# A change to a kernel

A Trainium2 kernel in raw Bass. Each change is traced through the code before it is run; then its result is given, and at the end why.

## The inputs

From the reference program:

~~~python
D_MODEL = 1024
BATCH = 1
SEQ = 256
DEPTH = 2
N_MIXERS = 2
N_ATTN_LAYERS = (DEPTH + 1) // 2
N_SSM_LAYERS = DEPTH // 2
HEAD_DIM = 64
N_HEADS = D_MODEL // (2 * HEAD_DIM)
Q_BLOCK = 128
REL_BUCKETS = 32
REL_MAX_DIST = 128
GROUP_CH = 16
GROUPS = D_MODEL // GROUP_CH
SSM_STATE = 64
SSM_CHUNK = 128
D_FF = 2816
FFN_RESIDUAL = 0.5
PLE_DIM = 256
N_NORMS = 8
RMS_EPS = 1e-6
NEG_INF = -1e30
DEPTH_2 = 1
N_Q_HEADS = 8
N_KV_HEADS = 2
WINDOW = 128
ATT_BLOCK = 128
N_BUCKETS = 32
MAX_DISTANCE = 128
REC_HEADS = 4
REC_KEY_DIM = 128
REC_VAL_DIM = 128
REC_CHUNK = 64
EPS = 1e-6
ATT_Q_W = N_Q_HEADS * HEAD_DIM
ATT_KV_W = N_KV_HEADS * HEAD_DIM
REC_K_W = REC_HEADS * REC_KEY_DIM
REC_V_W = REC_HEADS * REC_VAL_DIM
IN_W = ATT_Q_W + 2 * ATT_KV_W + 2 * REC_K_W + 2 * REC_V_W + 2 * D_MODEL
_drawn_inputs = setup_inputs
def setup_inputs(seed=0):
    out = dict(first_inputs(seed))
    for name, value in second_inputs(seed + 1).items():
        if name != "x":
            out[name + "_2"] = value
    return out
def setup_inputs(seed=0):
    import zlib
    import numpy as np
    out = dict(_drawn_inputs(seed))
    spreads = {}
    factors = {'ssm_lam_re': 64.0,
     'ssm_b_re': 2.856,
     'ssm_b_im': 2.865,
     'ssm_c_re': 2.846,
     'ssm_c_im': 2.875,
     'ssm_b_glu': 8.0,
     'rel_bias_2': 3.139,
     'norm_ffn1_2': 6.564,
     'norm_mix_2': 4.636,
     'attn_sinks_2': 64.0,
     'rec_norm_2': 34.198,
     'norm_ffn2_2': 6.859,
     'norm_ple_2': 64.0,
     'w_ple_gate_2': 2.921}
    for name, (base, spread) in spreads.items():
        noise = np.random.default_rng([zlib.crc32(name.encode()), seed]).standard_normal(out[name].shape)
        drawn = base * np.exp(spread * noise) if base else spread * noise
        out[name] = __import__('jax').numpy.asarray(drawn.astype(out[name].dtype))
    for name, factor in factors.items():
        out[name] = (out[name] * factor).astype(out[name].dtype)
    return out
~~~

## The kernel

This version passes the check below. Parts that the changes do not touch are left out, as marked.

~~~python
import math
from contextlib import ExitStack
import numpy as np
import concourse.bass as bass
from concourse import mybir
D = 1024
S = 256
FF = 2816
NF = FF // 128
U = 2048
HU = U // 2
NRAW = 4
NSPLIT = 4
AHEAD = 3
FILL = (1, 2)
LEAD = 18
MF = 2
AF = 2
T = 4
NC = S // T
NG = 23
NROW = 2
MAGIC = 12582912.0
TWO_PI = 6.2831850051879883
class I:
    @staticmethod
    def tensor_tensor(*a, **k):
        return lambda e: e.tensor_tensor(*a, **k)
    @staticmethod
    def tensor_scalar(*a, **k):
        return lambda e: e.tensor_scalar(*a, **k)
    @staticmethod
    def scalar_tensor_tensor(*a, **k):
        return lambda e: e.scalar_tensor_tensor(*a, **k)
    @staticmethod
    def tensor_copy(*a, **k):
        return lambda e: e.tensor_copy(*a, **k)
    @staticmethod
    def tensor_reduce(*a, **k):
        return lambda e: e.tensor_reduce(*a, **k)
    @staticmethod
    def tensor_tensor_scan(*a, **k):
        return lambda e: e.tensor_tensor_scan(*a, **k)
    @staticmethod
    def reciprocal(*a, **k):
        return lambda e: e.reciprocal(*a, **k)
    @staticmethod
    def memset(*a, **k):
        return lambda e: e.memset(*a, **k)
    @staticmethod
    def activation(*a, **k):
        return lambda e: e.activation(*a, **k)
    @staticmethod
    def matmul(*a, **k):
        return lambda e: e.matmul(*a, **k)
    @staticmethod
    def transpose(*a, **k):
        return lambda e: e.transpose(*a, **k)
class Queue:
    def __init__(self, sem):
        self.sem, self.count, self.ops, self.seen = sem, 0, [], {}
    def wait(self, *toks):
        for sem, value in toks:
            if self.seen.get(id(sem), 0) < value:
                self.seen[id(sem)] = value
                self.ops.append(lambda e, s=sem, v=value: e.wait_ge(s, v))
    def do(self, op, *toks):
        self.wait(*toks)
        self.count += 1
        self.ops.append(lambda e: op(e).then_inc(self.sem, 1))
        return (self.sem, self.count)
    def link(self, op, *toks):
        return self.do(op, *toks, (self.sem, self.count))
    def quiet(self, op):
        self.ops.append(op)
    def run(self, e):
        for op in self.ops:
            op(e)
def program(nc, w, rows, cols, pT, b1c, ssm_s, ssm_b, ssm_c, ssm_cc, oh, idn, eo, x, out, scr):
    f32, f32r, i32 = mybir.dt.float32, mybir.dt.float32r, mybir.dt.int32
    ALU, ACT, AX = mybir.AluOpType, mybir.ActivationFunctionType, mybir.AxisListType
    MUL, ADD, SUB, MAX = ALU.mult, ALU.add, ALU.subtract, ALU.max
    ctx = ExitStack()
    with ctx:
        def sb(name, shape, dt=f32):
            return ctx.enter_context(nc.sbuf_tensor(name, shape, dt))
        def sem(name):
            return ctx.enter_context(nc.semaphore(name))
# ... lines 89 to 91 left out
        X = sb("X", [128, 2, D])
        xn = sb("xn", [128, 2, D])
        xhi = sb("xhi", [128, 8, S], f32r)
        xlo = sb("xlo", [128, 8, S], f32r)
        hhi = sb("hhi", [128, 4, S], f32r)
        hlo = sb("hlo", [128, 4, S], f32r)
        wk = sb("wk", [128, 4 * S])
        sg = wk[:, 0:2 * S].rearrange("p (f t) -> p f t", f=2)
        hf = wk[:, 2 * S:4 * S].rearrange("p (f t) -> p f t", f=2)
# ... lines 101 to 104 left out
        idt = sb("idt", [128, 128])
        b1t = sb("b1t", [128, 1024 // 4])
        ct = sb("ct", [128, 32])
        SW = 21248
        SC = sb("SC", [128, SW])
        PS = ctx.enter_context(nc.psum_tensor("PS", [128, 8, 512], f32))
        V, A, G, PE, SP = (Queue(sem(n)) for n in ("s_dve", "s_act", "s_pool", "s_pe", "s_sp"))
# ... lines 112 to 115 left out
        def load(dst, src, *toks, q=SP, **kw):
            s = sem(f"s_ld{small[0]}")
            small[0] += 1
            q.wait(*toks)
            q.quiet(lambda e: e.dma_start(dst, src, **kw).then_inc(s, 16))
            return (s, 16)
        n_units = w.shape[0]
        n_half = 2 * n_units
        lo_tok = {}
        pe_done = {}
        loaded = [0]
        split_n = [0]
        def load_unit(u):
            slot = u % NRAW
            if u >= NRAW:
                SP.wait(lo_tok[2 * (u - NRAW) + 1])
            SP.quiet(lambda e: e.dma_start(raw[:, slot, :], w[u]).then_inc(s_raw[slot], 16))
        def split(v):
            u, half, slot = v // 2, v % 2, v % NSPLIT
            src = raw[:, u % NRAW, half * HU:(half + 1) * HU]
            hi, lo = whi[:, slot, :], wlo[:, slot, :]
            there = (s_raw[u % NRAW], 16 * (u // NRAW + 1))
            free = [pe_done[v - NSPLIT]] if v >= NSPLIT else []
            t = A.do(I.activation(hi, src, ACT.Copy), there, *free)
            lo_tok[v] = V.do(I.tensor_tensor(lo, src, hi.bitcast(f32), SUB), t)
            if half and u + NRAW < n_units:
                load_unit(u + NRAW)
        def use(v, now=True):
            while split_n[0] <= min(v + AHEAD, n_half - 1) and (split_n[0] < NSPLIT or split_n[0] - NSPLIT in pe_done):
                split(split_n[0])
                split_n[0] += 1
            if now:
                PE.wait(lo_tok[v])
            return whi[:, v % NSPLIT, :], wlo[:, v % NSPLIT, :]
        vn = [0]
        def next_half(now=True):
            v = vn[0]
            vn[0] += 1
            return (v, *use(v, now))
        def mm(o, l, r, start, stop):
            PE.quiet(I.matmul(o, l, r, start=start, stop=stop))
        def mm_t(o, l, r, start, stop):
            return PE.do(I.matmul(o, l, r, start=start, stop=stop))
        bf = [[] for _ in range(8)]
        fillers = []
        def fill(n=1):
            while n and fillers:
                g = fillers.pop(0)
                if next(g, g) is not g:
                    fillers.append(g)
                    n -= 1
        def drain():
            while fillers:
                fill()
# ... lines 170 to 172 left out
        def load_row(i):
            slot = i % NROW
            if i >= NROW:
                SP.wait(g_free[i - NROW])
            SP.quiet(lambda e: e.dma_start(gr[:, slot, :], rows[g_order[i]:g_order[i] + 1, :].to_broadcast([128, D]))
                     .then_inc(s_g[slot], 16))
        def row():
            i = gn[0]
            gn[0] += 1
            return gr[:, i % NROW, :], (s_g[i % NROW], 16 * (i // NROW + 1)), i
        def row_done(i, tok):
            g_free[i] = tok
            if held:
                held.append(i)
            elif i + NROW < NG:
                load_row(i + NROW)
        held = []
        stc = [0]
        def stat(n=1):
            stc[0] += n
            assert stc[0] <= 640
            return st[:, stc[0] - n:stc[0]]
        t_x = [load(X[:, h, :], x[0, 128 * h:128 * h + 128, :]) for h in range(2)]
        t_id = load(idt[:, :], idn)
# ... lines 197 to 207 left out
        def rstd(ss, n, width, tok):
            ms, r = stat(n), stat(n)
            t = G.do(I.tensor_scalar(ms, ss, 1.0 / width, 1e-6, MUL, ADD), *tok)
            t = G.do(I.tensor_tensor(r, ms, mh[:, 0:n], ALU.pow), t, t_mh)
            return r, t
# ... lines 213 to 215 left out
        xT_tok = []
        def transposed(h, banks, xt_in):
            for kq in range(2):
                b = banks[kq]
                PE.wait(*bf[b], t_id, xt_in)
                for i in range(4):
                    o, a = PS[:, b, 128 * i:128 * i + 128], xn[:, h, 128 * (4 * kq + i):128 * (4 * kq + i) + 128]
# ... lines 223 to 234 left out
        h_free = [[] for _ in range(4)]
        sg_free = [[], []]
        hf_free = [[], []]
        TRB = ((4, 5), (6, 7))
        def settle(src=None, w=1.0, post=True, hook=None, banks=TRB, make=None):
            if src and post:
                g1, tg1, gi1 = row()
# ... lines 242 to 244 left out
            def wk_free():
                return jt or [*sg_free[0], *sg_free[1], *hf_free[0], *hf_free[1]]
            def half(h):
# ... lines 248 to 283 left out
                yield
                (make or transposed)(h, banks[h], t)
            halves = [half(0), half(1)]
            for i, h in enumerate((0, 0, 1, 0, 1, 0, 1, 1)):
                next(halves[h], None)
                if i == 4 and hook:
                    hook()
            for f in range(2):
                sg_free[f] = hf_free[f] = list(jt)
        def flat(b):
            return PS[:, b:b + 2, :].rearrange("p a n -> p (a n)")
        def ybank(toks, base=0):
            return lambda h: (flat(base + 2 * h), [toks[h]], (base + 2 * h, base + 2 * h + 1))
        def as_run(parts, base=0, by=((), ())):
            toks = []
            for h in range(2):
                PE.wait(*by[h])
                for v, hi, lo, ahi, alo, first, last in parts:
                    PE.wait(lo_tok[v])
                    l_hi, l_lo = ahi[:, 128 * h:128 * h + 128], alo[:, 128 * h:128 * h + 128]
                    for i, (l, r) in enumerate(((l_hi, hi), (l_hi, lo), (l_lo, hi))):
                        for c in range(2):
                            o = PS[:, base + 2 * h + c, :]
                            args = (o, l, r[:, 512 * c:512 * c + 512], first and i == 0, last and i == 2)
                            if i == 2 and c == 1:
                                t = mm_t(*args)
                            else:
                                mm(*args)
                    if h:
                        pe_done[v] = t
                toks.append(t)
            return toks
        def linear_as(ahi, alo, kts, base=0, toks=(), head=1, tail=1, by_half=False,
                      ktoks=lambda k: (), n_fill=1):
            for b in range(base, base + 4):
                PE.wait(*bf[b])
            groups = [list(range(head))] + [[k] for k in range(head, kts - tail)] + [list(range(kts - tail, kts))]
            for ks in filter(None, groups):
                parts = []
                for k in ks:
                    v, hi, lo = next_half(len(ks) == 1)
                    parts.append((v, hi, lo, *(a[k] if isinstance(a, list) else a[:, k, :] for a in (ahi, alo)), k == 0, k == kts - 1))
                    PE.wait(*ktoks(k))
                if by_half and len(ks) > 1:
                    t = as_run(parts, base, (toks[:2], toks[2:]))
                else:
                    PE.wait(*toks)
                    t = as_run(parts, base)
                fill(n_fill)
            return t
        def ws_mm(o, hi, lo, c=slice(0, S)):
            hi, lo = (a.rearrange("p (k n) -> p k n", k=8) for a in (hi, lo))
            for k in range(8):
                mm(o, hi[:, k, :], xhi[:, k, c], k == 0, False)
                mm(o, hi[:, k, :], xlo[:, k, c], False, False)
                if k < 7:
                    mm(o, lo[:, k, :], xhi[:, k, c], False, False)
            return mm_t(o, lo[:, 7, :], xhi[:, 7, c], False, True)
        def ws_half(o):
            v, hi, lo = next_half()
            pe_done[v] = ws_mm(o, hi, lo)
            fill(FILL[0])
            return pe_done[v]
        def ffn():
            h_tok = {}
            def up(f):
                b = 4 + f % 3
                PE.wait(*bf[b], *xT_tok)
                ws_half(PS[:, b, 0:S])
                t = ws_half(PS[:, b, S:2 * S])
                ts = A.do(I.activation(sg[:, f % 2, :], PS[:, b, 0:S], ACT.Silu), t, *sg_free[f % 2])
                tm = V.do(I.tensor_tensor(hf[:, f % 2, :], PS[:, b, S:2 * S], sg[:, f % 2, :], MUL),
                          ts, *hf_free[f % 2])
                bf[b] = [tm]
                sg_free[f % 2] = [tm]
                th = A.do(I.activation(hhi[:, f % 4, :], hf[:, f % 2, :], ACT.Copy), tm, *h_free[f % 4])
                tl = V.do(I.tensor_tensor(hlo[:, f % 4, :], hf[:, f % 2, :], hhi[:, f % 4, :].bitcast(f32), SUB), th)
                hf_free[f % 2] = [tl]
                h_tok[f] = tl
            def down(j):
                last = j == NF // 2 - 1
                parts = []
                for f in (2 * j, 2 * j + 1):
                    v, hi, lo = next_half(not last)
                    if f == 0:
                        for b in range(4):
                            PE.wait(*bf[b])
                    PE.wait(h_tok[f])
                    parts.append((v, hi, lo, hhi[:, f % 4, :], hlo[:, f % 4, :], f == 0, f == NF - 1))
                    if not last:
                        h_free[f % 4] = [as_run(parts)[1]]
                        parts = []
                        fill(FILL[1])
                if last:
                    t = as_run(parts)
                    h_free[2 * j % 4] = h_free[(2 * j + 1) % 4] = [t[1]]
                    return t
            for j in range(NF // 2):
                up(2 * j)
                up(2 * j + 1)
                if j == NF // 2 - 1:
                    xT_free[:] = [pe_done[vn[0] - 1]]
                if j:
                    down(j - 1)
            return down(NF // 2 - 1)
        def ple_start(layer):
            pr = SC[:, 2 * D:2 * D + 2 * S].rearrange("p (k t) -> p k t", k=2)
            tp = load(pr, pT[layer], *sc_free)
            ta = A.do(I.activation(phi[:, 0:2, :], pr, ACT.Copy), tp, *p_free)
            t_p[:] = [V.do(I.tensor_tensor(plo[:, 0:2, :], pr, phi[:, 0:2, :].bitcast(f32), SUB), ta)]
        t_p = []
        def ple(y, w, post, normed, last=None):
            prj = SC[:, 0:2 * D].rearrange("p (h n) -> p h n", h=2)
            tpj = linear_as(phi, plo, 2, base=4, toks=t_p, head=2, tail=0)
            p_free[:] = [tpj[1]]
            tc = []
            def keep():
                for h in range(2):
                    tc.append(A.do(I.activation(prj[:, h, :], flat(4 + 2 * h), ACT.Copy), tpj[h], *sc_free))
                    bf[4 + 2 * h] = bf[5 + 2 * h] = [tc[h]]
            settle(y, w, post, hook=keep, banks=((0, 1), (2, 3)))
            t = linear_as(xhi, xlo, 8, base=4, toks=xT_tok, head=4, tail=2, by_half=True)
            xT_free[:] = [t[1]]
            m_tok = []
            for h in range(2):
                ts = A.do(I.activation(xn[:, h, :], flat(4 + 2 * h), ACT.Sigmoid), t[h], *xn_free[h])
                bf[4 + 2 * h] = bf[5 + 2 * h] = [ts]
                m_tok.append(V.do(I.tensor_tensor(prj[:, h, :], prj[:, h, :], xn[:, h, :], MUL), ts, tc[h]))
                xn_free[h] = [m_tok[h]]
            settle(lambda h: (prj[:, h, :], [m_tok[h]], ()), 1.0, normed, make=last)
            sc_free.extend([xt[0], xt[1]])
        sc_free = []
        p_free = []
        class Cut:
            def __init__(self, at=0):
                self.at = at
            def __call__(self, n):
                self.at += n
                assert self.at <= SW, self.at
                return SC[:, self.at - n:self.at]
        def in128(a):
            return a.rearrange("p (b t) -> p b t", t=128)
        def turned(a):
            return in128(a)[:, :, ::-1]
        bias = {}
        def bias_load(k, at, nh):
            cut = Cut(at)
            tab, vec, ohs = cut(16), cut(384), cut(384)
            bias[k] = (tab, vec, ohs, load(tab[0:32, 0:nh], b1c_tab[k], *sc_free), load(ohs[0:32, :], oh, *sc_free))
        def bias_tiles(k, big, nh, hole):
            tab, vec, ohs, t1, t2 = bias[k]
            big = big.rearrange("p (h k) -> p h k", h=nh)
            PE.wait(*bf[7], t1, t2)
            t = mm_t(PS[0:nh, 7, 0:384], tab[0:32, 0:nh], ohs[0:32, :], True, True)
            t = V.do(I.tensor_copy(vec[0:nh, :], PS[0:nh, 7, 0:384]), t, *sc_free)
            bf[7] = [t]
            tm = [V.do(I.memset(vec[0:nh, a:b], -1e30), t) for a, b in hole]
            ts = load(scr[k, 0:nh, :], vec[0:nh, :], t, *tm)
            toks = []
            base = scr.offset + k * 16 * 384
            for a, o, n in ((0, 0, 256), (256, 128, 128)):
                src = bass.AP(tensor=scr.tensor, offset=base + o, ap=[[1, 128], [384, nh], [1, n]])
                toks.append(load(big[:, :, a:a + n], src, ts, *sc_free))
            bias[k] = (big, toks)
        b1c_tab = [ssm_s[0][0:32, :], ssm_s[0][32:64, 0:8]]
        def diff_attention():
# ... lines 450 to 457 left out
            tg8 = V.do(I.tensor_scalar(g8, b1t[:, 0:128], 0.8, None, MUL), t_b1)
            t = linear_as(xhi, xlo, 8, toks=xT_tok, head=4, by_half=True)
            for h in range(2):
                tvv = A.do(I.activation(vv[:, h, :], flat(2 * h), ACT.Copy), t[h], *sc_free)
                bf[2 * h] = bf[2 * h + 1] = [tvv]
            lam, le = stat(4), stat(2)
            lv, lp = hf[:, 0, :], hf[:, 1, 0:128]
            tl = load(lv, ssm_s[2].to_broadcast([128, 256]))
            t1 = V.do(I.tensor_tensor(lp[:, 0:64], lv[:, 0:64], lv[:, 64:128], MUL), tl)
            t2 = V.do(I.tensor_tensor(lp[:, 64:128], lv[:, 128:192], lv[:, 192:256], MUL), tl)
            tl = V.do(I.tensor_reduce(lam[:, 0:2], lp.rearrange("p (a b) -> p a b", a=2), AX.X, ADD), t1, t2)
            hf_free[0] = hf_free[1] = [tl]
            tl = A.do(I.activation(le, lam[:, 0:2], ACT.Exp), tl)
            tl = V.do(I.tensor_tensor(lam[:, 2:3], le[:, 0:1], le[:, 1:2], SUB), tl)
            t_lamv = V.do(I.tensor_scalar(lam[:, 3:4], lam[:, 2:3], 0.2, None, ADD), tl)
# ... lines 473 to 478 left out
            def heads(i):
# ... lines 480 to 482 left out
                for h in range(i, 8, 2):
# ... lines 484 to 516 left out
                    yield
                    PE.wait(*bf[bo], *ta, t_id)
                    for c in range(3):
                        t = PE.do(I.transpose(PS[:, bo, 128 * c:128 * c + 128], at[:, 128 * c:128 * c + 128], idt[:, :]))
# ... lines 521 to 567 left out
            def there(k):
                if k == 6:
                    drain()
                return [t_o[k]]
# ... lines 572 to 598 left out
        def ssm_places():
            cut = Cut()
            wl = cut(32 * 2 * 128).rearrange("p (i k n) -> p i k n", i=32, k=2)
            kb_at = cut.at
            kb = cut(32 * T * 32).rearrange("p (i v n) -> p i v n", i=32, v=T)
            c_at = cut.at
            cst = cut(2 * 32 * T * 32).rearrange("p (k i v n) -> p k i v n", k=2, i=32, v=T)
            aT = cut(128).rearrange("p (a i k) -> p a i k", a=2, k=2)
            dsk = aT_d = cut(32)
            small_at = cut.at
            return dict(cut=cut, wl=wl, kb=kb, cst=cst, aT=aT, kb_at=kb_at, c_at=c_at, dsk=dsk, small_at=small_at)
# ... lines 610 to 623 left out
            def turns(o, f):
                ts(o, f, MAGIC, MAGIC, ADD, SUB)
                return tt(o, f, o, SUB)
# ... lines 627 to 666 left out
        def ssm_prep():
# ... lines 668 to 681 left out
            def bc(a):
                return a[:, :, None].to_broadcast([128, 32, 16])
# ... lines 684 to 696 left out
            def spread(q, op, o, place, *toks):
                for k in range(2):
                    for g in range(2):
                        r = slice(64 * g, 64 * g + 64)
                        t = q.do(op(cst[r, k, :, place, 16 * g:16 * g + 16], o[k][r]), *toks)
                return t
# ... lines 703 to 716 left out
            for g in range(2):
                P = slice(16 * g, 16 * g + 16)
# ... lines 719 to 741 left out
            for i in range(0, 32, 2):
                PE.wait(*bf[7], t_w, t_id)
                for n in range(4):
                    l = wst[:, n % 2, i + n // 2, :, :].rearrange("p s n -> p (s n)")
# ... lines 746 to 763 left out
        t_uS = [[], []]
        def by_place(h, banks, tx):
            b = banks[0]
            PE.wait(*bf[b], *bf[b + 1], t_id, tx)
            for i in range(8):
                t = PE.do(I.transpose(PS[:, b + i // 4, 128 * (i % 4):128 * (i % 4) + 128], xn[:, h, 128 * i:128 * i + 128], idt[:, :]))
# ... lines 770 to 781 left out
        def s5():
# ... lines 783 to 844 left out
            for m in range(2):
# ... lines 846 to 856 left out
                bf[4 + 2 * m] = bf[5 + 2 * m] = [ta]
                f = slice(4 * m, 4 * m + 4)
                ta = A.do(I.activation(xhi[:, f, :], yg[:, f, :], ACT.Copy), ta, *xT_free)
                tv = V.do(I.tensor_tensor(xlo[:, f, :], yg[:, f, :], xhi[:, f, :].bitcast(f32), SUB), ta, *xT_free)
                xT_tok.append(tv)
                if m == 0:
                    t_y0 = t
# ... lines 864 to 866 left out
            for i in lent:
                load_row(i + NROW)
            sg_free[0] = sg_free[1] = [*chain.done[0], *chain.done[1]]
            zb = [cut(2 * D).rearrange("p (h n) -> p h n", h=2)]
            g1, tg1, gi1 = row()
            g2, tg2, gi2 = row()
            t = linear_as(xhi, xlo, 8, ktoks=lambda k: [xT_tok[k // 4]])
            z1 = zb[0]
            for h in range(2):
                tz1 = V.link(I.tensor_tensor(z1[:, h, :], flat(2 * h), g1, ADD), t[h], tg1)
                bf[2 * h] = bf[2 * h + 1] = [tz1]
            row_done(gi1, tz1)
            t = linear_as(xhi, xlo, 8, toks=xT_tok, base=4, tail=2)
            xT_free[:] = [t[1]]
            m_tok = []
# ... lines 882 to 891 left out
        def mixers():
# ... lines 893 to 899 left out
            sgr = h4(S)
            ii = cut(2 * 512).rearrange("p (h n) -> p h n", h=2)
            bq = cut(4 * S)
            aT = cut(S)
            aq = h4(S)
            ak = cut(S)
            av = cut(2 * 128).rearrange("p (h n) -> p h n", h=2)
            sc, pr, aTT = (cut(768).rearrange("p (i n) -> p i n", i=2) for _ in range(3))
            both = cut.at
            stt = cut(7 * 512).rearrange("p (c n) -> p c n", c=7)
            khT = cut(2 * 512).rearrange("p (h n) -> p h n", h=2)
            sgm = Cut(both)(8 * 512).rearrange("p (j m t) -> p j m t", j=8, m=2)
            qq, kh = (xn[:, m, :].rearrange("p (h t) -> p h t", h=4) for m in range(2))
            d0, d1 = wk[:, :], flat4(pp[1])
            lb = stat(16)
            c5 = lambda a: a.rearrange("p h (c t) -> p (h c) t", t=32)
            tt = lambda o, a, b, op, *k: V.do(I.tensor_tensor(o, a, b, op), *k)
            ts = lambda o, a, s1, s2, o1, o2, *k: V.do(I.tensor_scalar(o, a, s1, s2, o1, o2), *k)
            p0, p1 = ct[:, 0:4], ct[:, 4:8]
            t = tt(lb[:, 0:4], p0, p1, MAX, t_ct)
            t1 = tt(lb[:, 4:8], p0, lb[:, 0:4], SUB, t)
            t2 = tt(lb[:, 8:12], p1, lb[:, 0:4], SUB, t)
            t = A.do(I.activation(lb[:, 4:12], lb[:, 4:12], ACT.Exp), t1, t2)
            t = tt(lb[:, 8:12], lb[:, 8:12], lb[:, 4:8], ADD, t)
            t = V.do(I.reciprocal(lb[:, 8:12], lb[:, 8:12]), t)
            t = tt(lb[:, 0:4], lb[:, 4:8], lb[:, 8:12], MUL, t)
            t_lb = ts(lb[:, 12:16], lb[:, 0:4], -1.0, 1.0, MUL, ADD, t)
            t_zero = V.do(I.memset(s_eo[:, 63:64], 0.0))
            def pair_ws():
                b = 4 + pair_ws.n % 2
                pair_ws.n += 1
                PE.wait(*bf[b], *xT_tok)
                ws_half(PS[:, b, 0:S])
                return b, ws_half(PS[:, b, S:2 * S])
            pair_ws.n = 0
            two = lambda b: PS[:, b, :].rearrange("p (h t) -> p h t", h=2)
            xnf = [*xn_free[0], *xn_free[1]]
            t_f = []
            for j in range(2):
                b, t = pair_ws()
                t = A.do(I.activation(fq[:, 2 * j:2 * j + 2, :], two(b), ACT.Sigmoid), t, *sc_free)
                bf[b] = [t]
                for h in (2 * j, 2 * j + 1):
                    t1 = ts(fq[:, h, :], fq[:, h, :], lb[:, 12 + h:13 + h], lb[:, h:h + 1], MUL, ADD, t, t_lb)
                    t_f += [t1, ts(kq[:, h, :], fq[:, h, :], -1.0, 1.0, MUL, ADD, t1)]
            t_q = []
            for j in range(2):
                b, t = pair_ws()
                t1 = A.do(I.activation(qq[:, 2 * j:2 * j + 2, :], two(b), ACT.Copy), t, *xnf)
                t_q += [A.do(I.activation(gg[:, 2 * j:2 * j + 2, :], two(b), ACT.Copy), t, *sc_free), t1]
                bf[b] = [t_q[-2]]
            zero = s_eo[:, 63:64]
            PE.wait(*bf[3], t_eo, *t_f, t_zero)
            mm(PS[:, 3, 0:S], zero.to_broadcast([128, 128]), fq[:, 0, :], True, True)
            A3 = PS[:, 3, 0:S].rearrange("p (g t) -> p g t", t=32)
            done = {}
            def scans():
                d5 = lambda a: a.rearrange("p (g t) -> p g t", t=32)
                f5 = c5(fq)
                wkf = [*sg_free[0], *sg_free[1], *hf_free[0], *hf_free[1]]
                t1 = V.do(I.tensor_copy(d0, flat4(fq)), *t_f, *wkf)
                t1 = V.do(I.memset(d5(d0)[:, :, 0:1], 0.0), t1)
                yield
                t2 = V.do(I.memset(d1, 0.0), *sc_free)
                t2 = V.do(I.tensor_copy(d5(d1)[:, :, 0:1], f5[:, :, 0:1]), t2, *t_f)
                yield
                t_B = V.do(I.tensor_tensor_scan(bq, d0, d1, 0.0, MUL, ADD), t1, t2)
                yield
                t3 = V.do(I.tensor_copy(d5(d0)[:, :, 0:31], f5[:, :, 1:32]), t_B)
                t3 = V.do(I.memset(d5(d0)[:, :, 31:32], 0.0), t3)
                yield
# ... lines 971 to 975 left out
                for f in range(2):
                    sg_free[f] = hf_free[f] = [t_K]
                yield
                done["K"] = tt(khf, khf, flat4(kq), MUL, t_K)
# ... lines 980 to 983 left out
            def intra():
                free = [[], [done["d"]]]
                tg = t_q
                for s in range(31, -1, -1):
                    i = s % 2
                    n = 32 - s
                    P = c5(pp[i])
# ... lines 991 to 995 left out
                    for k in range(4):
                        r = pp[i].rearrange("p h (g c t) -> p (h g) c t", g=2, c=4)[:, :, k, s:32]
                        o = A3[32 * k:32 * k + 32, :, s:32]
                        l = s_eo[:, 31 - s:63 - s]
                        t = PE.do(I.matmul(o, l, r, start=False, stop=True, skip_group_check=True))
                    free[i] = [t]
                    yield
                done["A"], done["P"] = t, tp
            def states():
                for h in range(2):
                    PE.wait(*bf[h], done["K"], t_id)
                    for i in range(4):
                        o, a = PS[:, h, 128 * i:128 * i + 128], kh[:, i, 128 * h:128 * h + 128]
                        t = PE.do(I.transpose(o, a, idt[:, :]))
                    t_kT = A.do(I.activation(khT[:, h, :], PS[:, h, :], ACT.Copy), t, *sc_free)
                    bf[h] = [t_kT]
                    yield
                done["kh"] = t
                t_s = None
                for c in range(7):
                    b = c % 2
                    rows_ = slice(32 * (c % 4), 32 * (c % 4) + 32)
                    PE.wait(*bf[b], t_kT, t_i)
                    for h in range(4):
                        f = slice(128 * h, 128 * h + 128)
                        t = mm_t(PS[:, b, f], khT[rows_, c // 4, f], ii[rows_, c // 4, f], True, True)
                    yield
                    if c == 0:
                        t_s = [A.do(I.activation(stt[:, 0, :], PS[:, b, :], ACT.Copy), t, *sc_free)]
                    else:
                        prev, t_s = t_s, []
                        for h in range(4):
                            f = slice(128 * h, 128 * h + 128)
                            t_s.append(V.do(I.scalar_tensor_tensor(stt[:, c, f], stt[:, c - 1, f], fin[:, 8 * h + c:8 * h + c + 1],
                                                                   PS[:, b, f], MUL, ADD), t, done["F"], *prev, *sc_free))
                    bf[b] = list(t_s)
                    yield
                b5 = bq.rearrange("p (h c t) -> p h c t", h=4, c=8)
                for hb in range(2):
                    PE.wait(*bf[hb], done["B"], *t_s)
                    mm(PS[:, hb, :], zero.to_broadcast([128, 128]), khT[:, 0, :], True, True)
                    for k in range(4):
                        c = 4 * hb + k
                        if c == 0:
                            continue
                        for h in range(4):
                            f = slice(128 * h, 128 * h + 128)
                            t = PE.do(I.matmul(PS[32 * k:32 * k + 32, hb, f], b5[:, h, c, :], stt[:, c - 1, f],
                                               start=False, stop=True, skip_group_check=True))
                    yield
                done["S"] = t
            def sliding():
# ... lines 1048 to 1050 left out
                for j in range(4):
# ... lines 1052 to 1077 left out
                    yield
                    PE.wait(*tp, t_id)
                    for i in range(2):
                        for c in range(3):
# ... lines 1082 to 1097 left out
                    yield
                    ta = A.do(I.activation(hhi[:, j, :], PS[:, 2, 0:S], ACT.Copy), t, *h_free[j])
                    tv = V.do(I.tensor_tensor(hlo[:, j, :], PS[:, 2, 0:S], hhi[:, j, :].bitcast(f32), SUB), ta, *h_free[j])
                    bf[2] = [tv]
                    yield
                done["att"] = tv
            def outputs():
                t_a = V.do(I.tensor_copy(aT, PS[:, 3, 0:S]), done["A"], *sc_free)
# ... lines 1106 to 1110 left out
                for hb in range(2):
                    PE.wait(t_a, done["S"])
                    for k in range(4):
                        r_ = slice(32 * k, 32 * k + 32)
                        for h in range(4):
                            f = slice(128 * h, 128 * h + 128)
                            t = PE.do(I.matmul(PS[r_, hb, f], a5[r_, h, hb, :], ii[r_, hb, f], start=False, stop=True,
                                               skip_group_check=True))
                    yield
                    for h in range(4):
                        f = slice(128 * h, 128 * h + 128)
                        tsr.append(A.do(I.activation(xr[:, hb, f], PS[:, hb, f], ACT.Square, accum_out=ssr[:, 4 * hb + h:4 * hb + h + 1]),
                                        t, done["kh"], done["K"], done["B"]))
# ... lines 1124 to 1127 left out
                for hb in range(2):
                    for h in range(4):
                        f = slice(128 * h, 128 * h + 128)
                        tn = V.do(I.tensor_scalar(xr[:, hb, f], PS[:, hb, f], rr[:, 4 * hb + h:4 * hb + h + 1], None, MUL), t)
                    yield
                    PE.wait(tn)
                    for h in range(4):
                        o, a = PS[:, hb, 128 * h:128 * h + 128], xr[:, hb, 128 * h:128 * h + 128]
                        t5 = PE.do(I.transpose(o, a, idt[:, :]))
                    xn_free[0] = xn_free[1] = [t5, done["B"], done["K"], done["kh"]]
                    yield
                    p = PS[:, hb, :].rearrange("p (h t) -> p h t", h=4)
                    f = slice(128 * hb, 128 * hb + 128)
                    t6 = V.do(I.scalar_tensor_tensor(rec[:, :, f], p, ct[:, 8:9], sgr[:, :, f], MUL, MUL), t5, t_rg, done["P"])
                    bf[hb] = [t6]
# ... lines 1143 to 1145 left out
            fin = stat(32)
            def recurrence():
                yield from scans()
                yield from intra()
            fillers.append(recurrence())
            t_aq = []
            for j in range(2):
                b, t = pair_ws()
                t_aq.append(A.do(I.activation(turned(flat4(aq[:, 2 * j:2 * j + 2, :])), in128(PS[:, b, :]), ACT.Copy), t, *sc_free))
                bf[b] = [t_aq[-1]]
                fill(MF)
            b = 4 + pair_ws.n % 2
            pair_ws.n += 1
            PE.wait(*bf[b])
            t = ws_half(PS[:, b, 0:S])
            t_ak = A.do(I.activation(ak, PS[:, b, 0:S], ACT.Copy), t, *sc_free)
            bf[b] = [t_ak]
            b = 4 + pair_ws.n % 2
            pair_ws.n += 1
            PE.wait(*bf[b])
            v, hi, lo = next_half()
            for h in range(2):
                o = PS[:, b, 128 * h:128 * h + 128]
                for k in range(8):
                    f = slice(128 * k, 128 * k + 128)
                    l_hi, l_lo = (a[:, k, 128 * h:128 * h + 128] for a in (xhi, xlo))
                    mm(o, l_hi, hi[:, f], k == 0, False)
                    mm(o, l_hi, lo[:, f], False, False)
                    t = mm_t(o, l_lo, hi[:, f], False, k == 7)
            pe_done[v] = t
            t_av = A.do(I.activation(av, PS[:, b, 0:S].rearrange("p (h n) -> p h n", h=2), ACT.Copy), t, *sc_free)
            bf[b] = [t_av]
            fill(MF)
            PE.wait(*bf[0], *bf[1])
            for c in range(4):
                v, hi, lo = next_half()
                for k in range(2):
                    kt = 2 * c + k
                    for h in range(2):
                        l_hi, l_lo = (a[:, kt, 128 * h:128 * h + 128] for a in (xhi, xlo))
                        f = slice(512 * k, 512 * k + 512)
                        mm(PS[:, h, :], l_hi, hi[:, f], kt == 0, False)
                        mm(PS[:, h, :], l_hi, lo[:, f], False, False)
                        t = mm_t(PS[:, h, :], l_lo, hi[:, f], False, kt == 7)
                pe_done[v] = t
                fill(MF)
            for h in range(2):
                t_i = A.do(I.activation(ii[:, h, :], PS[:, h, :], ACT.Copy), t, *sc_free)
                bf[h] = [t_i]
            def later():
                yield from states()
                while "A" not in done:
                    yield
                yield from outputs()
            while "B" not in done:
                fill()
            fillers.append(sliding())
            first = later()
            fillers.append(first)
            for j in range(2):
                b, t = pair_ws()
                t_rg = A.do(I.activation(sgr[:, 2 * j:2 * j + 2, :], two(b), ACT.Sigmoid), t, *sc_free)
                bf[b] = [t_rg]
                fill(MF)
            while "S" not in done:
                fill()
            t_sg = []
            for j in range(8):
                b, t = pair_ws()
                t_sg.append(A.do(I.activation(sgm[:, j, :, :], two(b), ACT.Sigmoid), t, done["S"]))
                bf[b] = [t_sg[-1]]
                fill(MF)
            drain()
            xT_free[:] = [t]
            ta = A.do(I.activation(xhi[:, 0:4, :], gg, ACT.Copy), done["rec"], *xT_free)
            t_rec = V.do(I.tensor_tensor(xlo[:, 0:4, :], gg, xhi[:, 0:4, :].bitcast(f32), SUB), ta, *xT_free)
            xT_tok.clear()
            k4 = lambda a: a.rearrange("p (m k n) -> p m k n", m=2, k=4)
            place = [(xhi[:, 4 + j, :], xlo[:, 4 + j, :]) for j in range(4)] + [(phi[:, j, :], plo[:, j, :]) for j in range(2)]
            place += [(xhi[:, j, :], xlo[:, j, :]) for j in range(2)]
            last = []
            for j in range(8):
                v, hi, lo = next_half()
                b = 4 + j % 4
                PE.wait(*bf[b], done["att"])
                for m, (ahi, alo) in enumerate(((hhi, hlo), (xhi, xlo))):
                    o = PS[:, b, S * m:S * m + S]
                    if m:
                        PE.wait(t_rec)
                    for k in range(4):
                        mm(o, k4(hi)[:, m, k, :], ahi[:, k, :], k == 0, False)
                        mm(o, k4(hi)[:, m, k, :], alo[:, k, :], False, False)
                        t = mm_t(o, k4(lo)[:, m, k, :], ahi[:, k, :], False, k == 3)
                pe_done[v] = t
                t1 = tt(sgm[:, j, :, :], two(b), sgm[:, j, :, :], MUL, t, t_sg[j])
                bf[b] = [t1]
                last.append(tt(sgm[:, j, 0, :], sgm[:, j, 0, :], sgm[:, j, 1, :], ADD, t1))
                if j < 6:
                    ta = A.do(I.activation(place[j][0], sgm[:, j, 0, :], ACT.Copy), last[j], *xT_free, *p_free)
                    xT_tok.append(V.do(I.tensor_tensor(place[j][1], sgm[:, j, 0, :], place[j][0].bitcast(f32), SUB), ta))
            for j in (6, 7):
                ta = A.do(I.activation(place[j][0], sgm[:, j, 0, :], ACT.Copy), last[j], t)
                xT_tok.append(V.do(I.tensor_tensor(place[j][1], sgm[:, j, 0, :], place[j][0].bitcast(f32), SUB), ta))
            for f in range(4):
                h_free[f] = [t]
            t = linear_as([p[0] for p in place], [p[1] for p in place], 8, tail=2, ktoks=lambda k: [xT_tok[k]])
            xT_free[:] = p_free[:] = [t[1]]
            sc_free[:] = [xT_tok[-1]]
            return t
        b1snk = sb("snkt", [128, 8])
# ... lines 1256 to 1258 left out
        for layer in range(2):
# ... lines 1260 to 1268 left out
            if layer == 0:
                t = diff_attention()
                settle(ybank(t, 4), banks=((0, 1), (2, 3)))
            else:
                s5()
# ... lines 1274 to 1279 left out
        s_eo = sb("eo_t", [128, 64])
        t_eo = load(s_eo[:, 0:63], eo)
        bias_load(1, SW - 784, 8)
        t = ffn()
        bias_tiles(1, SC[:, 0:8 * 384], 8, [(0, 128), (256, 384)])
        settle(ybank(t), 0.5, False)
        t = mixers()
        settle(ybank(t), 1.0, False)
        ple_start(2)
        t = ffn()
        def store(h, banks, t):
            SP.wait(t)
            SP.quiet(lambda e: e.dma_start(out[0, 128 * h:128 * h + 128, :], xn[:, h, :]).then_inc(s_out, 16))
        ple(ybank(t), 0.5, False, False, last=store)
        SP.wait((s_out, 32))
        assert vn[0] == n_half and gn[0] == NG, (vn, n_half, gn)
        block = ctx.enter_context(nc.Block())
        block.sync(SP.run)
        block.gpsimd(G.run)
        block.scalar(A.run)
        block.vector(V.run)
        block.tensor(PE.run)
def pack(i):
    units = []
    def ws(*tiles):
        units.append(np.concatenate([t.reshape(8, 128, 128).transpose(1, 0, 2).reshape(128, HU) for t in tiles], 1))
    def rows_(m, n=1024):
        per = U // n
        k = m.reshape(-1, per, 128, n)
        for j in range(k.shape[0]):
            units.append(k[j].transpose(1, 0, 2).reshape(128, U))
    def ffn(w_in, w_out):
        down = w_out.reshape(NF // 2, 256, D)
        for j in range(NF // 2):
            for f in (2 * j, 2 * j + 1):
                ws(w_in[:, 128 * f:128 * f + 128], w_in[:, FF + 128 * f:FF + 128 * f + 128])
            if j:
                rows_(down[j - 1])
        rows_(down[NF // 2 - 1])
    for l in range(2):
        ffn(i["ffn_w_in"][l, 0], i["ffn_w_out"][l, 0])
        if l == 0:
            qkv = i["attn_w_qkv"][0]
            rows_(qkv[:, 2 * D:])
            for h in range(8):
                ws(qkv[:, 128 * h:128 * h + 128], qkv[:, D + 128 * h:D + 128 * h + 128])
            rows_(i["attn_w_o"][0])
        else:
            rows_(i["ssm_w_glu"][0][:, 0:D])
            rows_(i["ssm_w_glu"][0][:, D:])
        ffn(i["ffn_w_in"][l, 1], i["ffn_w_out"][l, 1])
        rows_(i["ple_w_proj"][l])
        rows_(i["ple_w_gate"][l])
    ffn(i["w_ffn1_in_2"][0], i["w_ffn1_out_2"][0])
    w = i["w_in_2"][0]
    aq, ak, av, rq, rf, ri, rg, ga, gb = np.split(w, np.cumsum([512, 128, 128, 512, 512, 512, 512, 1024]), axis=1)
    cut = lambda m, j: m[:, 128 * j:128 * j + 128]
    for m in (rf, rq):
        for j in range(2):
            ws(cut(m, 2 * j), cut(m, 2 * j + 1))
    head = lambda h: aq[:, 64 * h:64 * h + 64]
    for j in range(2):
        ws(*(np.concatenate([head(n), head(n + 4)], 1) for n in (2 * j, 2 * j + 1)))
    ws(ak, av)
    rows_(ri, 512)
    for j in range(2):
        ws(cut(rg, 2 * j), cut(rg, 2 * j + 1))
    for j in range(8):
        ws(cut(ga, j), cut(gb, j))
    wa = i["w_att_proj_2"][0].reshape(8, 64, D)
    wa = np.concatenate([wa[h] for n in range(4) for h in (n, n + 4)], 0)
    pairs = [np.concatenate([cut(wa, j), cut(i["w_rec_proj_2"][0], j)], 0) for j in range(8)]
    for j in range(4):
        ws(pairs[2 * j], pairs[2 * j + 1])
    rows_(i["w_out_2"][0])
    ffn(i["w_ffn2_in_2"][0], i["w_ffn2_out_2"][0])
    rows_(i["w_ple_proj_2"][0])
    rows_(i["w_ple_gate_2"][0])
    return np.stack(units)
def bucket_rows():
    n = np.maximum(255 - np.arange(384), 0)
    nf = np.maximum(n, 1).astype(np.float32)
    large = 16 + (np.log(nf / np.float32(16)) / np.float32(math.log(8)) * np.float32(16)).astype(np.int32)
    b = np.where(n < 16, n, np.minimum(large, 31))
    return (np.arange(32)[:, None] == b[None, :]).astype(np.float32)
def layout(i):
    i = {k: np.asarray(v) for k, v in i.items()}
    c = np.ascontiguousarray
    g = i["norm_g"]
    rows = [g[0, j] for j in range(8)] + [g[1, 0], g[1, 1], g[1, 2], i["ssm_b_glu"][0, :D], i["ssm_b_glu"][0, D:]]
    rows += [g[1, j] for j in range(3, 8)]
    rows += [i[n][0] for n in ("norm_ffn1_2", "norm_mix_2", "norm_ffn2_2", "norm_ple_2")] + [i["norm_final_2"]]
    rows = np.stack(rows)
    assert rows.shape[0] == NG
    cols = np.zeros((128, 32), np.float32)
    cols[:, 0:4] = i["lb_param_2"][0].reshape(4, 128).T
    cols[:, 4:8] = i["lb_param_2"][1].reshape(4, 128).T
    cols[:, 8] = i["rec_norm_2"][0]
    b1c = np.zeros((128, 256), np.float32)
    b1c[:, 0:128] = i["attn_subln_g"][0][None, :]
    pT = np.stack([m[0].T.reshape(2, 128, S).transpose(1, 0, 2) for m in (i["p"][0], i["p"][1], i["p_2"][0])])
    tab = np.zeros((64, 16), np.float32)
    tab[0:32] = i["rel_bias"]
    tab[32:64, 0:8] = i["rel_bias_2"]
    st = lambda a: a.reshape(32, 2, 64).transpose(1, 2, 0).reshape(128, 32)
    ldt = np.repeat(i["ssm_log_dt"][0].reshape(32, 2).T, 64, axis=0)
    dsk = np.zeros((128, 32), np.float32)
    dsk[:, :] = np.tile(i["ssm_d"][0].reshape(32, 32).T, (4, 1))
    par = np.stack([st(i["ssm_lam_re"][0]), st(i["ssm_lam_im"][0]), ldt, dsk])
    def own(a):
        return a.reshape(32, 2, 64, 16).transpose(1, 2, 0, 3).reshape(128, 32, 16)
    def padded(a):
        o = np.zeros((2, 64, 32, 2, 16), np.float32)
        for k in range(2):
            o[k, :, :, k, :] = a.reshape(32, 2, 64, 16)[:, k].transpose(1, 0, 2)
        return o.reshape(128, 32, 32)
    sb_ = np.stack([own(i[n][0]) for n in ("ssm_b_re", "ssm_b_im")])
    ct_ = [i[n][0].transpose(0, 2, 1) for n in ("ssm_c_re", "ssm_c_im")]
    sc_ = np.stack([padded(a) for a in ct_])
    scc = np.stack([own(a) for a in ct_])
    eo = np.zeros((128, 63), np.float32)
    eo[:, 31] = 1.0
    return {
        "w": pack(i), "rows": rows, "cols": cols, "pT": c(pT), "b1c": b1c, "tab": tab, "par": c(par),
        "lam": c(i["attn_lam"][0].reshape(1, 256)), "snk": c(i["attn_sinks_2"][0].reshape(1, 8)),
        "sb": sb_, "sc": sc_, "scc": scc, "oh": bucket_rows(),
        "idn": np.eye(128, dtype=np.float32), "eo": eo, "x": c(i["x"]),
    }
def kernel(**inputs):
    import concourse.bacc as bacc
    from concourse.bass_utils import run_bass_kernel_spmd
    a = layout(inputs)
    nc = bacc.Bacc("TRN2", target_bir_lowering=False, num_devices=1)
    d = {k: nc.dram_tensor("in_" + k, v.shape, mybir.dt.float32, kind="ExternalInput").ap() for k, v in a.items()}
    out = nc.dram_tensor("out_0", (1, S, D), mybir.dt.float32, kind="ExternalOutput").ap()
    scr = nc.dram_tensor("scratch", (2, 16, 384), mybir.dt.float32).ap()
    program(nc, d["w"], d["rows"], d["cols"], d["pT"], d["b1c"], (d["tab"], d["par"], d["lam"], d["snk"]),
            d["sb"], d["sc"], d["scc"], d["oh"], d["idn"], d["eo"], d["x"], out, scr)
    r = run_bass_kernel_spmd(nc, [{"in_" + k: v for k, v in a.items()}], core_ids=[0])
    return r.results[0]["out_0"]
~~~

## The check

Each version is built for the chip and then run in the instruction-level simulator with its race detector on. The run must end, and the outputs must be finite and agree with the reference within bounds. A version can fail by a data race, a semaphore race, a deadlock, NaN or inf, wrong values, a read of memory that it has not written, or a refusal by the build. The simulator fills memory that was never written with NaN and refuses most reads of bytes that still belong to an earlier tile. The race detector takes semaphore waits and drains, with what follows from them, as order. Queue order serves between TensorE's matmuls and transposes, except in the row-tile case below; on another engine it does not order a compute instruction's write after an earlier compute instruction's read, whatever the distance. It also counts as data races, when nothing orders them, two engines on one PSUM bank and 32-partition quadrant, reads included; two matmuls from different row tiles of one tiling mode into one bank and quadrant; and two Pool instructions in which different Q7 cores both read or both write the same 16 partitions, the cores being counted from each operand's start partition. A wait on an engine's compute instruction covers its earlier compute instructions. Most reads of SBUF or PSUM bytes last written under another tensor's name are refused, padding included.

## Change 1, to the kernel above

~~~diff
--- before.py
+++ after.py
@@ -344,8 +344,44 @@
             pe_done[v] = ws_mm(o, hi, lo)
             fill(FILL[0])
             return pe_done[v]
+        def as_512(banks):
+            parts = [next_half(False) for _ in range(4)]
+            toks = []
+            for h in range(2):
+                PE.wait(*bf[banks[h]], *xT_tok[2 * h:2 * h + 2])
+                for c, (v, hi, lo) in enumerate(parts):
+                    PE.wait(lo_tok[v])
+                    for k in range(2):
+                        l_hi, l_lo = (a[:, 2 * c + k, 128 * h:128 * h + 128] for a in (xhi, xlo))
+                        f = slice(512 * k, 512 * k + 512)
+                        o = PS[:, banks[h], :]
+                        mm(o, l_hi, hi[:, f], c == k == 0, False)
+                        mm(o, l_hi, lo[:, f], False, False)
+                        t = mm_t(o, l_lo, hi[:, f], False, c == 3 and k == 1)
+                    if h:
+                        pe_done[v] = t
+                toks.append(t)
+            return toks
         def ffn():
             h_tok = {}
+            t = as_512((4, 5))
+            t_h = []
+            for h in range(2):
+                ts = A.do(I.activation(sg[:, h, :], PS[:, 4 + h, 0:S], ACT.Silu), t[h], *sg_free[h])
+                t_h.append(V.do(I.tensor_tensor(hf[:, h, :], PS[:, 4 + h, S:2 * S], sg[:, h, :], MUL), ts, *hf_free[h]))
+                bf[4 + h] = sg_free[h] = [t_h[h]]
+            def turn():
+                PE.wait(*bf[7], t_id)
+                for h in range(2):
+                    PE.wait(t_h[h])
+                    for f in range(2):
+                        t = PE.do(I.transpose(PS[:, 7, S * f + 128 * h:S * f + 128 * h + 128], hf[:, h, 128 * f:128 * f + 128], idt[:, :]))
+                    hf_free[h] = [t]
+                p = PS[:, 7, :].rearrange("p (f t) -> p f t", f=2)
+                th = A.do(I.activation(hhi[:, 0:2, :], p, ACT.Copy), t, *h_free[0], *h_free[1])
+                tl = V.do(I.tensor_tensor(hlo[:, 0:2, :], p, hhi[:, 0:2, :].bitcast(f32), SUB), th)
+                bf[7] = [tl]
+                h_tok[0] = h_tok[1] = tl
             def up(f):
                 b = 4 + f % 3
                 PE.wait(*bf[b], *xT_tok)
@@ -378,13 +414,14 @@
                     t = as_run(parts)
                     h_free[2 * j % 4] = h_free[(2 * j + 1) % 4] = [t[1]]
                     return t
-            for j in range(NF // 2):
+            for j in range(1, NF // 2):
                 up(2 * j)
+                if j == 1:
+                    turn()
                 up(2 * j + 1)
                 if j == NF // 2 - 1:
                     xT_free[:] = [pe_done[vn[0] - 1]]
-                if j:
-                    down(j - 1)
+                down(j - 1)
             return down(NF // 2 - 1)
         def ple_start(layer):
             pr = SC[:, 2 * D:2 * D + 2 * S].rearrange("p (k t) -> p k t", k=2)
@@ -934,6 +971,10 @@
             pair_ws.n = 0
             two = lambda b: PS[:, b, :].rearrange("p (h t) -> p h t", h=2)
             xnf = [*xn_free[0], *xn_free[1]]
+            t = as_512((0, 1))
+            for h in range(2):
+                t_i = A.do(I.activation(ii[:, h, :], PS[:, h, :], ACT.Copy), t[h], *sc_free)
+                bf[h] = [t_i]
             t_f = []
             for j in range(2):
                 b, t = pair_ws()
@@ -1176,22 +1217,6 @@
             t_av = A.do(I.activation(av, PS[:, b, 0:S].rearrange("p (h n) -> p h n", h=2), ACT.Copy), t, *sc_free)
             bf[b] = [t_av]
             fill(MF)
-            PE.wait(*bf[0], *bf[1])
-            for c in range(4):
-                v, hi, lo = next_half()
-                for k in range(2):
-                    kt = 2 * c + k
-                    for h in range(2):
-                        l_hi, l_lo = (a[:, kt, 128 * h:128 * h + 128] for a in (xhi, xlo))
-                        f = slice(512 * k, 512 * k + 512)
-                        mm(PS[:, h, :], l_hi, hi[:, f], kt == 0, False)
-                        mm(PS[:, h, :], l_hi, lo[:, f], False, False)
-                        t = mm_t(PS[:, h, :], l_lo, hi[:, f], False, kt == 7)
-                pe_done[v] = t
-                fill(MF)
-            for h in range(2):
-                t_i = A.do(I.activation(ii[:, h, :], PS[:, h, :], ACT.Copy), t, *sc_free)
-                bf[h] = [t_i]
             def later():
                 yield from states()
                 while "A" not in done:
@@ -1310,11 +1335,11 @@
             units.append(k[j].transpose(1, 0, 2).reshape(128, U))
     def ffn(w_in, w_out):
         down = w_out.reshape(NF // 2, 256, D)
-        for j in range(NF // 2):
+        rows_(np.concatenate([w_in[:, 0:256], w_in[:, FF:FF + 256]], 1), 512)
+        for j in range(1, NF // 2):
             for f in (2 * j, 2 * j + 1):
                 ws(w_in[:, 128 * f:128 * f + 128], w_in[:, FF + 128 * f:FF + 128 * f + 128])
-            if j:
-                rows_(down[j - 1])
+            rows_(down[j - 1])
         rows_(down[NF // 2 - 1])
     for l in range(2):
         ffn(i["ffn_w_in"][l, 0], i["ffn_w_out"][l, 0])
@@ -1334,6 +1359,7 @@
     w = i["w_in_2"][0]
     aq, ak, av, rq, rf, ri, rg, ga, gb = np.split(w, np.cumsum([512, 128, 128, 512, 512, 512, 512, 1024]), axis=1)
     cut = lambda m, j: m[:, 128 * j:128 * j + 128]
+    rows_(ri, 512)
     for m in (rf, rq):
         for j in range(2):
             ws(cut(m, 2 * j), cut(m, 2 * j + 1))
@@ -1341,7 +1367,6 @@
     for j in range(2):
         ws(*(np.concatenate([head(n), head(n + 4)], 1) for n in (2 * j, 2 * j + 1)))
     ws(ak, av)
-    rows_(ri, 512)
     for j in range(2):
         ws(cut(rg, 2 * j), cut(rg, 2 * j + 1))
     for j in range(8):
~~~

### Trace

**Step 1. The diff by hunk.**
- `as_512(banks)` is new. It takes four weight halves and writes two PSUM banks of [128, 512] with tokens on partitions. It reads `xhi`/`xlo`, waits on `bf`, `xT_tok` and `lo_tok`, and sets `pe_done`.
- The head of `ffn()` runs `as_512((4, 5))`, a Silu into `sg[:, h, :]` and a product into `hf[:, h, :]`. The nested `turn()` transposes `hf` into bank 7 and fills `hhi`/`hlo` slots 0 and 1.
- The `ffn` loop starts at j = 1, with `turn()` between `up(2)` and `up(3)`.
- `mixers` runs `as_512((0, 1))` at its start and writes `ii`. The old block for `ii`, with its `fill(MF)` calls, is removed.
- `pack` writes the first 256+256 columns of `w_in` as two row units, and `ri` moves ahead of `rf`.

**Step 2. Do the weight units match?** `rows_(..., 512)` has `per` = 4, and 1024 rows make 2 units of 4 k-tiles × 512, so 4 halves of 2 k-tiles each. The old j = 0 pass used 2 `ws` units, also 4 halves. `as_512` reads `hi[:, f]` with f = 512k and k-tile 2c + k, for c = 0..3. In `mixers`, `ri` keeps 2 units and moves to the front in both pack and code. `vn[0] == n_half` is kept.

**Step 3. Are all four splits issued before `PE.wait(lo_tok[v])`?** In the first ffn, v = 0: `use(0)` splits halves 0..3, since `split_n < NSPLIT`. Then `use(1)` wants half 4, needs `0 in pe_done`, and stops. `lo_tok[0..3]` exist. At a later start v0, half v0+3 needs `pe_done[v0-1]`, which the previous consumer has recorded by then. `pe_done[v]` is set in the h = 1 pass, the last read of the half. No key is missing and no slot wait is circular.

**Step 4. Banks of `as_512`.** For h = 0 the group opens with start at c = k = 0 in bank 4 and closes at c = 3, k = 1; `c == k == 0` means both are zero. h = 1 uses bank 5, so no two groups share a bank. Each output is 512 fp32, one full bank. `PE.wait(*bf[banks[h]], ...)` guards reuse. `xT_tok[2 * h:2 * h + 2]` matches the existing `toks[:2], toks[2:]` split; the append lines in `transposed` are left out, so the order of the tokens rests on that use.

**Step 5. First results.** `ts` waits `t[h]` and reads bank 4+h columns 0:256. The product on VectorE waits `ts`, reads columns 256:512 and writes `hf[:, h, :]`. `hf[:, 0, :]` holds tokens 0..127 × features 0..255, and `hf[:, 1, :]` tokens 128..255. Both slots of `hf` are now live until `turn` has read them. `hf_free[0]` and `hf_free[1]` are not touched here; only `bf[4 + h] = sg_free[h] = [t_h[h]]` is set.

**Step 6. Is `hf` read before it is reused?** The loop runs `up(2)` first, and only then `turn()`. In `up(2)`, f % 2 = 0 and b = 4 + 2 = 6:
- PE: two `ws_half` into bank 6, ending in token t.
- ACT: `sg[:, 0, :]` is written after t and `sg_free[0]` = `t_h[0]`.
- VectorE: `I.tensor_tensor(hf[:, f % 2, :], ...)` writes `hf[:, 0, :]`, waiting `ts` and `*hf_free[0]`.

At that moment `hf_free[0]` still holds its value from before `ffn`'s head, because `hf_free[h] = [t]` is set only inside `turn()`, which has not been called. So this write carries no wait on any transpose.

Next on the PE queue come `turn`'s transposes, reading `hf[:, 0, 128 * f:128 * f + 128]`. Their waits are `*bf[7], t_id` and `t_h[0]`. `t_h[0]` is the earlier product.

**Step 7. Does anything else order the two?** The direction write-then-read would need PE to wait `up(2)`'s `tm`. `bf[6] = [tm]`, but the next PE use of bank 6 is f = 5. Any filler in `up(2)`'s two `ws_half` calls is emitted before `ts` and `tm`, so it cannot carry that token. `bf[7]` was last set before this `tm` too. The other direction would need VectorE to wait the transposes; `tm` waits `ts`, and `ts` waits t, the last matmul of bank 6, which precedes the transposes on PE. The engines are independent processors that meet only at semaphores, as the Trainium skill (Architecture) states. After t, PE goes on to the transposes of `hf[:, 0, :]` while ACT runs Silu and VectorE overwrites the same bytes. Nothing orders them, in the first ffn and in each of the six.

In time, PE may well read the old data first, since the Silu lies between; the values might then be right. The race detector goes by waits, and no wait exists. Were the write to land first, features of block f = 2 would be transposed as tokens, a wrong value.

**Step 8. `hf[:, 1, :]`.** `up(3)` comes after `turn()`, and `hf_free[1] = [t]` then names the h = 1 transposes. That slot is ordered. `turn` also overwrites `hf_free[0]`, which `up(2)` had set to its `tl`. `up(4)` then waits only a PE token, but `down(0)` has PE wait `h_tok[0]`, `turn`'s later VectorE token, before `up(4)`'s matmuls. That later reuse closes.

**Step 9. The rest of `turn`.** Four fp32 transposes fill bank 7 at 256f + 128h, giving [feature, token] with f major, which `p` reads back. The Copy and the subtraction use bank 7 one after the other through `th`, each with one PSUM input. `hhi` slots 0 and 1 wait `h_free`. Bank 7 in `ssm_prep` is guarded by `bf[7]`; whether that code yields before setting it is in lines left out.

**Step 10. `mixers`.** `ii` is written after `*sc_free`, as before. `states` waits `t_i`, the h = 1 copy, and an ACT wait covers the earlier copy. Banks 0 and 1 are guarded by `bf[0]`, `bf[1]`. The lost fills are not replaced one for one, but the unchanged `while "B" not in done: fill()` still guarantees `done["B"]` before `later()` is queued, and later fills and `drain()` take the remaining steps.

**Step 11. Weighing.** Build, counts, banks and deadlock checks close. The one fault is certain in the wait structure: `up(2)` on VectorE writes `hf[:, 0, :]` while PE's `turn` transposes read it, with no semaphore path either way. It is met in the very first ffn, before any output. Wrong values are only possible, by timing, so a data race is the expected first report.

Verdict before the run: it fails with a data race (chance of passing: 4 in 100).

### Result

The version failed with a data race.

~~~text
RaceCondition: Single-core race (core 0)
WRITE(wk) without proper synchronization with prior op READ(wk) which is PE instruction #113, but this WRITE is only synchronized with PE instructions through #112.
Prior Instruction I-7009 :  PE Matmult out=[dt.float32@PS_set+3584:[[4096, 128], [1, 128]]] in=[dt.float32@idt_set:[[128, 128], [1, 128]], dt.float32@wk_set+512:[[1024, 128], [1, 128]]] start_tensor_calc=True stop_tensor_calc=True is_transpose=True tile_size=(128, 128) tile_position=(0, 0)  update:S[s_pe]++1
Current Instruction I-3315 : DVE TensorTensor wait:S[s_act]>=18 out=[dt.float32@wk_set+512:[[1024, 128], [1, 256]]] in=[dt.float32@PS_set+3328:[[4096, 128], [1, 256]], dt.float32@wk_set:[[1024, 128], [1, 256]]] op=AluOpType.mult  update:S[s_dve]++1
~~~

## Trying a fix

Step 6 found it: `wk_set+512` is `hf[:, 0, :]`, PE #113 is `turn`'s first transpose into bank 7, and #112 ends `up(2)`'s matmuls into bank 6. `up(2)`'s product must wait for the transposes; emitting `turn` between those matmuls and that product supplies the token through `hf_free[0]`.

~~~diff
--- before.py
+++ after.py
@@ -388,4 +388,6 @@
                 ws_half(PS[:, b, 0:S])
                 t = ws_half(PS[:, b, S:2 * S])
+                if f == 2:
+                    turn()
                 ts = A.do(I.activation(sg[:, f % 2, :], PS[:, b, 0:S], ACT.Silu), t, *sg_free[f % 2])
                 tm = V.do(I.tensor_tensor(hf[:, f % 2, :], PS[:, b, S:2 * S], sg[:, f % 2, :], MUL),
@@ -417,6 +419,4 @@
             for j in range(1, NF // 2):
                 up(2 * j)
-                if j == 1:
-                    turn()
                 up(2 * j + 1)
                 if j == NF // 2 - 1:
~~~

`turn` now sets `hf_free[0]` and `hf_free[1]` before `up(2)` and `up(3)` emit their products, so both writes wait for the transposes. PE order, weight halves and filler positions stay the same, and `up(2)`'s own `hf_free[0]` is no longer overwritten. The transposes wait only for the earlier products, so no cycle arises. The remaining risk is a second fault, chiefly in how left-out filler code holds bank 7. Chance of passing: 84 in 100.

The patched version passed the check.

The run confirms that the race is gone and that no second fault follows; the patched version was not run on a chip. The patch cures the fault and keeps the change. `up(2)`'s Silu now queues behind `turn`'s Copy on ScalarE, and its product behind `turn`'s subtraction on VectorE. Calling `turn()` before `up(2)` in the loop would give the product the same wait; that was not run, and filler lines that may use bank 7 are left out. "The transposes wait only for the earlier products" is false: `turn` also has `PE.wait(*bf[7], t_id)`.

## Why change 1 failed

Deciding rule, from the check and the message: an overwrite must be ordered after an earlier read by another engine, through semaphore waits or drains and what follows from them. In the kernel before the change, `hf_free[f % 2] = [tl]` gave that order: it named the last reader of the slot before the next `up` of that slot was queued.

On a chip the hazard is real: the Trainium skill (Architecture) treats engines as independent unless semaphores join them. The transposes probably read first, but nothing forces it; not run.

The trace in hindsight. The forecast was right, and steps 6 and 7 decided it. The pass of the patched version, which differs only in where `turn()` is called, settles for the simulator the doubts weighed in steps 2 to 5, 9 and 10: unit order, split slots, banks and the moved `ii`. It does not test step 8's path for `up(4)`: there `turn()` runs before `up(2)` stores its `tl`, so `hf_free[0]` is no longer overwritten by a PE token. Step 4 rested on the unseen appends in `transposed`, and step 9 left bank 7 in `ssm_prep` open for the same reason; the pass shows no fault at either. The trace named no second fault, and none appeared.

To carry over. When a change parks data in a buffer for a reader queued later, check that the reader's token is stored in the buffer's free list before the code queues the next writer of that slot, or that the writer's other waits already put it after the reader. A free list filled after a writer is queued does nothing for that writer.
